# A change to a kernel

A Trainium2 kernel in Tile. Each change is traced through the code before it is run; then its result is given, and at the end why.

## The inputs

From the reference program:

~~~python
D_MODEL = 1024
BATCH = 1
SEQ = 512
DEPTH = 2
CHUNK = 64
Q_BLOCK = 128
EPS = 1e-6
RET_HEADS = 4
RET_DK = 64
RET_DV = 64
RET_THETA = 10000.0
DIFF_HEADS = 4
DIFF_DK = 64
DIFF_DV = 2 * DIFF_DK
ROPE_THETA = 500000.0
ROPE_DIMS = DIFF_DK // 4
GLA_HEADS = 4
GLA_DK = 32
GLA_DV = 64
GLA_RANK = 16
GLA_TAU = 16.0
RET_W = RET_HEADS * RET_DV
DIFF_W = DIFF_HEADS * DIFF_DV
GLA_W = GLA_HEADS * GLA_DV
MIX_WIDTH = RET_W + DIFF_W + GLA_W
IN_SPLITS = (RET_HEADS * RET_DK, RET_HEADS * RET_DK, RET_W, RET_W,
             DIFF_HEADS * 2 * DIFF_DK, DIFF_HEADS * 2 * DIFF_DK, DIFF_W,
             GLA_HEADS * GLA_DK, GLA_HEADS * GLA_DK, GLA_W, GLA_RANK, GLA_W)
IN_WIDTH = sum(IN_SPLITS)
N_EXPERTS = 32
N_GROUPS = 8
EXPERTS_PER_GROUP = N_EXPERTS // N_GROUPS
TOP_K = 2
GROUP_SCORE_K = 2
D_EXPERT = 512
MOE_BLOCK = 256
kernel_name = "hybrid_ret_diff_gla_grouped_moe_adaln"
~~~

The reference program's inputs, by name, type and shape:

~~~text
x: float32 [1, 512, 1024]
c: float32 [1, 1024]
positions: int32 [1, 512]
w_mod: float32 [2, 1024, 6144]
b_mod: float32 [2, 6144]
norm1_g: float32 [2, 1024]
norm2_g: float32 [2, 1024]
w_in: float32 [2, 1024, 3344]
ret_norm_g: float32 [2, 64]
diff_q_g: float32 [2, 64]
diff_k_g: float32 [2, 64]
lam_q1: float32 [2, 64]
lam_k1: float32 [2, 64]
lam_q2: float32 [2, 64]
lam_k2: float32 [2, 64]
diff_sub_g: float32 [2, 128]
gla_w_a2: float32 [2, 16, 128]
gla_b_a: float32 [2, 128]
gla_norm_g: float32 [2, 64]
w_out: float32 [2, 1024, 1024]
router_w: float32 [1024, 32]
router_b: float32 [32]
w_gate: float32 [2, 32, 1024, 512]
w_up: float32 [2, 32, 1024, 512]
w_down: float32 [2, 32, 512, 1024]
~~~

## The kernel

This version passes the check below.

~~~python
import math
from contextlib import ExitStack
import numpy as np
import concourse.bass as bass
import concourse.tile as tile
from concourse.bass import ds
from concourse import mybir
from concourse._compat import with_exitstack
F32 = mybir.dt.float32
F32R = mybir.dt.float32r
I32 = mybir.dt.int32
U8 = mybir.dt.uint8
AF = mybir.ActivationFunctionType
OP = mybir.AluOpType
AX = mybir.AxisListType
ENG = mybir.EngineType
PSUM = bass.MemoryType.PSUM
DEPTH, S, D, NT, KD = 2, 512, 1024, 4, 8
NE, NG, FE = 32, 8, 512
EPS = 1e-6
NEG = -1.0e30
COLS = {"dq": (1024, 512), "dk": (1536, 512), "dv": (2048, 512), "rqk": (0, 512), "rvg": (512, 512),
        "gqkv": (2560, 512), "ga": (3072, 272)}
def _constants():
    c, a = {}, {}
    p = np.arange(128)
    s, t = p[:, None], p[None, :]
    c["ident"] = np.eye(128)
    c["iota"] = np.broadcast_to(np.arange(128.0), (128, 128))
    c["ustrict"] = (s < t)
    c["ones"] = np.ones((128, 128))
    c["gidx"] = np.broadcast_to(8.0 - np.arange(8.0), (128, 8))
    c["eidx"] = np.broadcast_to(32.0 - np.arange(32.0), (128, 32))
    ifr = np.float32(1.0) / (10000.0 ** (np.arange(32) / 32.0)).astype(np.float32)
    ifd = np.float32(1.0) / (500000.0 ** (np.arange(8) / 8.0)).astype(np.float32)
    c["ifreq"] = np.broadcast_to(np.concatenate([ifr, ifd]), (128, 40))
    lg = np.log(1.0 - 2.0 ** (-5.0 - np.arange(4.0)))
    c["rkdec"] = np.exp(lg[None, :] * (127.0 - p[:, None])) * 0.125
    g128 = np.zeros((128, 2))
    q = np.zeros((128, 2, 128))
    for hp in range(2):
        for b in range(2):
            q[b * 64:(b + 1) * 64, hp] = np.exp(lg[2 * hp + b] * (p + 1.0))[None]
            g128[b * 64:(b + 1) * 64, hp] = np.exp(lg[2 * hp + b] * 128.0)
    c["rg128"] = g128
    d = np.exp(lg[:, None, None] * np.abs(t - s)) * ((s // 64) <= (t // 64)) * 0.125
    a["rdec"] = np.stack([np.stack([d[2 * hp + b] for hp in range(2)]) for b in range(2)]).transpose(2, 0, 1, 3)
    a["rqdec"] = q
    w = np.zeros((128, 8, 128))
    for lv in range(7):
        L = 1 << lv
        m = (t // (2 * L)) * 2 * L + L - 1
        w[:, lv] = np.where(t > m, (s > m) & (s <= t), (s > t) & (s <= m))
    w[:, 7] = s <= t
    a["wexp"] = w
    a["wsuf"] = (s > t)
    a["pad"] = np.zeros((128, 128))
    a["dmask"] = np.concatenate([np.zeros((128, 384)), np.where((s < 64) & (t >= 64), NEG, 0.0)], 1)
    def pack(c):
        off, cols, n = {}, [], 0
        for k, v in c.items():
            v = np.ascontiguousarray(np.asarray(v, np.float32).reshape(128, -1))
            off[k] = (n, v.shape[1])
            cols.append(v)
            n += v.shape[1]
        return np.ascontiguousarray(np.concatenate(cols, 1)), off
    masks = [s == t]
    for lv in range(6):
        L = 1 << lv
        masks.append(((s // (2 * L)) == (t // (2 * L))) & ((s // L) != (t // L)))
    masks.append((s < 64) & (t >= 64))
    return pack(c), pack(a), np.ascontiguousarray(np.stack(masks, 1).astype(np.float32).reshape(128, -1))
(CONST, COFF), (CATT, AOFF), MASKS = _constants()
class _Pool:
    count = 0
    def __init__(self, pool):
        self.pool = pool
    def tile(self, shape, dt=F32, tag=None, **kw):
        _Pool.count += 1
        tag = tag or f"u{_Pool.count}"
        return self.pool.tile(shape, dt, tag=tag, name=f"{tag}_{_Pool.count}", **kw)
@with_exitstack
def hybrid_trunk(ctx: ExitStack, tc: tile.TileContext, x, c, positions, w_mod, b_mod, norm1_g, norm2_g, w_in,
                 ret_norm_g, diff_q_g, diff_k_g, lam_q1, lam_k1, lam_q2, lam_k2, diff_sub_g,
                 gla_w_a2, gla_b_a, gla_norm_g, w_out, router_w, router_b, w_gate, w_up, w_down,
                 const, catt, masks, out, dbg=None, depth=DEPTH, ngrp=NG, nslot=17):
    nc = tc.nc
    V, A, G, T, SP = nc.vector, nc.scalar, nc.gpsimd, nc.tensor, nc.sync
    cp = _Pool(ctx.enter_context(tc.tile_pool(name="const", bufs=1)))
    dr = _Pool(ctx.enter_context(tc.tile_pool(name="dram", bufs=1, space=bass.MemoryType.DRAM)))
    big = _Pool(ctx.enter_context(tc.tile_pool(name="big", bufs=nslot)))
    def slot(shape, dt=F32):
        return big.tile(shape, dt, tag="B8")
    def dump(name, ap):
        if dbg and name in dbg:
            SP.dma_start(dbg[name], ap)
    def bcast(src, n, parts=128):
        return bass.AP(tensor=src.tensor, offset=src.offset, ap=[[0, parts], [1, n]])
    def col(src):
        return src.rearrange("(p o) -> p o", o=1)
    K = cp.tile([128, CONST.shape[1]])
    SP.dma_start(K, const)
    X = cp.tile([128, NT, D])
    for i in range(NT):
        SP.dma_start(X[:, i], x[0, i * 128:(i + 1) * 128, :])
    MK = cp.tile([128, 8, 128], U8)
    mf = slot([128, 8, 128])
    A.dma_start(mf, masks.rearrange("p (l t) -> p l t", l=8))
    G.tensor_copy(MK, mf)
    def cst(name):
        o, n = COFF[name]
        return K[:, o:o + n]
    ident = cst("ident")
    one_c = cp.tile([128, 1])
    G.memset(one_c, 1.0)
    ones_r = cp.tile([1, 32])
    G.memset(ones_r, 1.0)
    cc = cp.tile([128, KD])
    A.dma_start(cc, c.rearrange("b (k p) -> p (b k)", p=128))
    posi = cp.tile([128, NT], I32)
    A.dma_start(posi, positions.rearrange("b (i p) -> p (b i)", p=128))
    rw = cp.tile([128, KD, NE])
    A.dma_start(rw, router_w.rearrange("(k p) e -> p k e", p=128))
    rb = cp.tile([128, NE])
    A.dma_start(rb, bcast(router_b, NE))
    gt2b = cp.tile([128, D])
    A.activation(cc, cc, AF.Silu)
    c32 = cp.tile([128, KD, 32])
    V.tensor_copy(c32, cc[:, :, None].to_broadcast([128, KD, 32]))
    RC = cp.tile([128, NT, 40])
    RS = cp.tile([128, NT, 40])
    def rotary_tables(w2):
        posf = w2([128, NT])
        V.tensor_copy(posf, posi)
        ang, k, r, t = [w2([128, NT, 40]) for n in range(4)]
        V.tensor_tensor(ang, posf[:, :, None].to_broadcast([128, NT, 40]),
                        cst("ifreq")[:, None, :].to_broadcast([128, NT, 40]), op=OP.mult)
        c1, c2 = 6.28125, float(np.float32(0.001934051513671875))
        c3 = 2.0 * math.pi - c1 - c2
        magic = 12582912.0
        for dst, ph in ((RS, 0.0), (RC, 0.25)):
            V.tensor_scalar(k, ang, 1.0 / (2.0 * math.pi), ph, op0=OP.mult, op1=OP.add)
            V.tensor_scalar(k, k, magic, None, op0=OP.add)
            V.tensor_scalar(k, k, -magic, None, op0=OP.add)
            V.tensor_scalar(r, k, -c1, None, op0=OP.mult)
            V.tensor_add(r, r, ang)
            for cx in (c2, c3):
                V.tensor_scalar(t, k, -cx, None, op0=OP.mult)
                V.tensor_add(r, r, t)
            if ph:
                V.tensor_scalar(r, r, math.pi / 2.0, None, op0=OP.add)
            V.tensor_scalar(r, r, 3.1415925, -3.1415925, op0=OP.min, op1=OP.max)
            A.activation(dst, r, AF.Sin)
    mods = dr.tile([depth, 6 * D])
    for l in range(depth):
        lam_init = 0.8 - 0.6 * math.exp(-0.3 * l)
        with ExitStack() as ps:
            rt = _Pool(ps.enter_context(tc.tile_pool(name=f"rt{l}", bufs=1)))
            att = ps.enter_context(ExitStack())
            sm = _Pool(att.enter_context(tc.tile_pool(name=f"sm{l}", bufs=1)))
            wk = _Pool(att.enter_context(tc.tile_pool(name=f"wk{l}", bufs=1)))
            pacc = _Pool(att.enter_context(tc.tile_pool(name=f"pacc{l}", bufs=1, space=PSUM)))
            pp = _Pool(att.enter_context(tc.tile_pool(name=f"pp{l}", bufs=1, space=PSUM)))
            ACC = pacc.tile([128, 4, 512])
            def bt():
                return pp.tile([128, 512], tag="t", bufs=2)
            def w4(shape, dt=F32):
                return wk.tile(shape, dt, tag="w4", bufs=4)
            def w2(shape, dt=F32):
                return wk.tile(shape, dt, tag="w2", bufs=8)
            def rsqrt(dst, ms, n):
                t = sm.tile([128, n], tag=f"rs{n}", bufs=2)
                A.activation(t, ms, AF.Ln)
                A.activation(dst, t, AF.Exp, scale=-0.5)
                V.tensor_mul(t, dst, dst)
                V.tensor_mul(t, t, ms)
                V.tensor_scalar(t, t, -0.5, 1.5, op0=OP.mult, op1=OP.add)
                V.tensor_mul(dst, dst, t)
            def mod_group(ml, g):
                br = slot([1, 2048])
                A.dma_start(br, b_mod[ml, g * 2048:(g + 1) * 2048].rearrange("(o n) -> o n", o=1))
                bank = bt()
                for k in range(KD):
                    wm = slot([128, 2048])
                    SP.dma_start(wm, w_mod[ml, k * 128:(k + 1) * 128, g * 2048:(g + 1) * 2048])
                    for j in range(4):
                        T.matmul(bank[32 * j:32 * j + 32, :], c32[:, k, :], wm[:, j * 512:(j + 1) * 512],
                                 start=(k == 0), stop=False)
                for j in range(4):
                    T.matmul(bank[32 * j:32 * j + 32, :], ones_r, br[:, j * 512:(j + 1) * 512], start=False, stop=True)
                mr = w2([128, 512])
                A.copy(mr, bank)
                A.dma_start(mods[ml, g * 2048:(g + 1) * 2048].rearrange("(j f) -> j f", j=4),
                            mr.rearrange("(j r) f -> j r f", j=4)[:, 0])
            if l == 0:
                rotary_tables(w2)
                mod_group(0, 0)
            CA = slot([128, 2048])
            A.dma_start(CA, catt[:, 0:2048])
            CB = slot([128, 2048])
            A.dma_start(CB[:, 0:512], catt[:, 2048:2560])
            gt1b = CB[:, 1024:2048]
            dmask = CB[:, 0:512]
            def catc(name):
                o, n = AOFF[name]
                return CA[:, o:o + n]
            g1 = sm.tile([128, KD])
            A.dma_start(g1, norm1_g[l].rearrange("(k p) -> p k", p=128))
            mgain = sm.tile([128, KD])
            for h in range(2):
                for b in range(2):
                    A.dma_start(mgain[64 * h:64 * h + 64, b:b + 1], col(ret_norm_g[l]))
                    A.dma_start(mgain[64 * h:64 * h + 64, 6 + b:7 + b], col(gla_norm_g[l]))
            dsg = sm.tile([128, 1])
            A.dma_start(dsg, col(diff_sub_g[l]))
            V.tensor_scalar(mgain[:, 2:6], dsg.to_broadcast([128, 4]), 1.0 - lam_init, None, op0=OP.mult)
            qkg = sm.tile([128, 2])
            rg16 = sm.tile([128, 2, 16])
            G.memset(qkg, 1.0)
            for n, gd in enumerate((diff_q_g, diff_k_g)):
                for h in range(2):
                    A.dma_start(qkg[64 * h + 16:64 * h + 64, n:n + 1], col(gd[l, 16:64]))
                A.dma_start(rg16[:, n], bcast(gd[l, 0:16], 16))
            lv = sm.tile([128, 4, 64])
            for n, ld in enumerate((lam_q1, lam_k1, lam_q2, lam_k2)):
                A.dma_start(lv[:, n], bcast(ld[l], 64))
            lt = sm.tile([128, 64])
            ls = sm.tile([128, 2])
            for n in range(2):
                V.tensor_tensor_reduce(out=lt, in0=lv[:, 2 * n], in1=lv[:, 2 * n + 1], scale=1.0, scalar=0.0,
                                       op0=OP.mult, op1=OP.add, accum_out=ls[:, n:n + 1])
            A.activation(ls, ls, AF.Exp)
            lam = sm.tile([128, 1])
            V.tensor_scalar(lam, ls[:, 0:1], ls[:, 1:2], lam_init, op0=OP.subtract, op1=OP.add)
            wa2 = sm.tile([17, 128])
            A.dma_start(wa2[0:16], gla_w_a2[l])
            A.dma_start(wa2[16:17], gla_b_a[l].rearrange("(o n) -> o n", o=1))
            sh1 = sm.tile([128, KD])
            sc1 = sm.tile([128, KD])
            A.dma_start(sh1, mods[l, 0:D].rearrange("(k p) -> p k", p=128))
            A.dma_start(sc1, mods[l, D:2 * D].rearrange("(k p) -> p k", p=128))
            V.scalar_tensor_tensor(sc1, sc1, 1.0, g1, op0=OP.add, op1=OP.mult)
            ss = sm.tile([128, NT])
            for i in range(NT):
                junk = w4([128, D])
                A.activation(junk, X[:, i], AF.Square, accum_out=ss[:, i:i + 1])
            V.tensor_scalar(ss, ss, 1.0 / D, EPS, op0=OP.mult, op1=OP.add)
            rstd = sm.tile([128, NT])
            rsqrt(rstd, ss, NT)
            xn = [slot([128, 2, D]) for _ in range(2)]
            for i in range(NT):
                V.tensor_scalar(xn[i // 2][:, i % 2], X[:, i], rstd[:, i:i + 1], None, op0=OP.mult)
            hhi = [slot([128, 4, 512], F32R) for _ in range(2)]
            hlo = [slot([128, 4, 512], F32R) for _ in range(2)]
            for k in range(KD):
                b = bt()
                for i in range(NT):
                    T.transpose(b[:, i * 128:(i + 1) * 128], xn[i // 2][:, i % 2, k * 128:(k + 1) * 128], ident)
                hf = w2([128, 512])
                V.tensor_scalar(hf, b, sc1[:, k:k + 1], sh1[:, k:k + 1], op0=OP.mult, op1=OP.add)
                A.copy(hhi[k // 4][:, k % 4], hf)
                V.tensor_sub(hlo[k // 4][:, k % 4], hf, hhi[k // 4][:, k % 4])
            def project(src, n, ah, al, done):
                for kh in range(2):
                    raw = slot([128, 4, n])
                    SP.dma_start(raw, src[kh * 512:(kh + 1) * 512].rearrange("(k p) f -> p k f", p=128))
                    for q in range(2):
                        hl = slot([128, 2, 2, n], F32R)
                        hi, lo = hl[:, 0], hl[:, 1]
                        A.copy(hi, raw[:, 2 * q:2 * q + 2])
                        V.tensor_sub(lo, raw[:, 2 * q:2 * q + 2], hi)
                        for i in range(NT):
                            tk = slice(i * 128, (i + 1) * 128)
                            for k in range(2):
                                for n3, (a, w) in enumerate(((ah, hi), (ah, lo), (al, hi))):
                                    T.matmul(ACC[:, i, :n], a[kh][:, 2 * q + k, tk], w[:, k, :],
                                             start=(kh == 0 and q == 0 and k == 0 and n3 == 0),
                                             stop=(kh == 1 and q == 1 and k == 1 and n3 == 2))
                            if kh == 1 and q == 1:
                                done(i, ACC[:, i, :n])
            P = {}
            def in_chunk(name):
                c0, n = COLS[name]
                pt = slot([128, NT, n])
                P[name] = pt
                def done(i, ps_):
                    if i % 2:
                        V.tensor_copy(pt[:, i], ps_)
                    else:
                        A.copy(pt[:, i], ps_)
                project(w_in[l, :, c0:c0 + n], n, hhi, hlo, done)
                dump(f"p_{name}_{l}", pt)
            qkT = {}
            rq = sm.tile([128, NT, 8])
            def diff_prep(n):
                pt = P[("dq", "dk")[n]]
                pf = pt.rearrange("p i n -> p (i n)")
                pg = pf.rearrange("p (g d) -> p g d", d=64)
                sq = slot([128, 2048])
                G.tensor_mul(sq, pf, pf)
                ms = sm.tile([128, NT * 8], tag="dms")
                V.tensor_reduce(ms, sq.rearrange("p (g d) -> p g d", d=64), axis=AX.X, op=OP.add)
                V.tensor_scalar(ms, ms, 1.0 / 64, EPS, op0=OP.mult, op1=OP.add)
                rr = sm.tile([128, NT * 8], tag="drr")
                rsqrt(rr, ms, NT * 8)
                if n == 0:
                    V.tensor_scalar(rq.rearrange("p i g -> p (i g)"), rr, 0.125, None, op0=OP.mult)
                else:
                    V.tensor_tensor(pg, pg, rr[:, :, None].to_broadcast([128, NT * 8, 64]), op=OP.mult)
                xg = w2([128, NT * 8, 16])
                G.tensor_tensor(xg, pg[:, :, 0:16], rg16[:, n][:, None, :].to_broadcast([128, NT * 8, 16]), op=OP.mult)
                tt = w2([128, 2, NT, 8, 8])
                t1, t2 = tt[:, 0], tt[:, 1]
                xv = xg.rearrange("p (i g) d -> p i g d", i=NT)
                pv = pt.rearrange("p i (g d) -> p i g d", d=64)
                cb = RC[:, :, 32:40][:, :, None, :].to_broadcast([128, NT, 8, 8])
                sb = RS[:, :, 32:40][:, :, None, :].to_broadcast([128, NT, 8, 8])
                G.tensor_tensor(t1, xv[:, :, :, 0:8], cb, op=OP.mult)
                G.tensor_tensor(t2, xv[:, :, :, 8:16], sb, op=OP.mult)
                G.tensor_tensor(pv[:, :, :, 0:8], t1, t2, op=OP.subtract)
                G.tensor_tensor(t1, xv[:, :, :, 0:8], sb, op=OP.mult)
                G.tensor_tensor(t2, xv[:, :, :, 8:16], cb, op=OP.mult)
                G.tensor_tensor(pv[:, :, :, 8:16], t1, t2, op=OP.add)
                tT = slot([128, 4, 512])
                for h in range(4):
                    b = bt()
                    for i in range(NT):
                        T.transpose(b[:, i * 128:(i + 1) * 128], pt[:, i, h * 128:(h + 1) * 128], ident)
                    A.activation(tT[:, h], b, AF.Copy, scale=qkg[:, n:n + 1])
                qkT[n] = tT
            def diff_tile(i):
                L = 128 * (i + 1)
                o = pp.tile([128, 512], tag="o", bufs=1)
                for h in range(4):
                    mx = sm.tile([128, 2], tag="mx", bufs=2)
                    nb = sm.tile([128, 2], tag="nb", bufs=2)
                    su = sm.tile([128, 2], tag="su", bufs=2)
                    es = []
                    for cc_ in range(2):
                        s_ps = pp.tile([128, 512], tag="s", bufs=1)
                        r0 = 64 * cc_
                        T.matmul(s_ps[:, :L], qkT[0][r0:r0 + 64, h, i * 128:(i + 1) * 128],
                                 qkT[1][r0:r0 + 64, h, 0:L], start=True, stop=True)
                        e = w2([128, 512])
                        V.tensor_tensor_reduce(out=e[:, :L], in0=s_ps[:, :L], in1=dmask[:, 512 - L:], scale=1.0,
                                               scalar=NEG, op0=OP.add, op1=OP.max, accum_out=mx[:, cc_:cc_ + 1])
                        es.append(e)
                    V.scalar_tensor_tensor(nb, mx, -1.0, rq[:, i, 2 * h:2 * h + 2], op0=OP.mult, op1=OP.mult)
                    for cc_ in range(2):
                        A.activation(es[cc_][:, :L], es[cc_][:, :L], AF.Exp, bias=nb[:, cc_:cc_ + 1],
                                     scale=rq[:, i, 2 * h + cc_:2 * h + cc_ + 1], accum_out=su[:, cc_:cc_ + 1])
                    V.reciprocal(su, su)
                    V.tensor_scalar(es[1][:, :L], es[1][:, :L], su[:, 1:2], lam, op0=OP.mult, op1=OP.mult)
                    V.scalar_tensor_tensor(es[0][:, :L], es[0][:, :L], su[:, 0:1], es[1][:, :L], op0=OP.mult,
                                           op1=OP.subtract)
                    b = bt()
                    for kb in range(i + 1):
                        T.transpose(b[:, kb * 128:(kb + 1) * 128], es[0][:, kb * 128:(kb + 1) * 128], ident)
                    aT = w2([128, 512])
                    A.copy(aT[:, :L], b[:, :L])
                    for kb in range(i + 1):
                        T.matmul(o[:, h * 128:(h + 1) * 128], aT[:, kb * 128:(kb + 1) * 128],
                                 P["dv"][:, kb, h * 128:(h + 1) * 128], start=(kb == 0), stop=(kb == i))
                A.copy(od[:, i], o)
            def ret_prep():
                pt = P["rqk"]
                pv = pt.rearrange("p i (a h d) -> p i (a h) d", a=2, h=4)
                cb = RC[:, :, 0:32][:, :, None, :].to_broadcast([128, NT, 8, 32])
                sb = RS[:, :, 0:32][:, :, None, :].to_broadcast([128, NT, 8, 32])
                rot = slot([128, NT, 512])
                rv_ = rot.rearrange("p i (g d) -> p i g d", d=64)
                ta, tb = w4([128, NT, 8, 32]), w4([128, NT, 8, 32])
                G.tensor_tensor(ta, pv[:, :, :, 0:32], cb, op=OP.mult)
                V.tensor_tensor(tb, pv[:, :, :, 32:64], sb, op=OP.mult)
                V.tensor_tensor(rv_[:, :, :, 0:32], ta, tb, op=OP.subtract)
                ta, tb = w4([128, NT, 8, 32]), w4([128, NT, 8, 32])
                G.tensor_tensor(ta, pv[:, :, :, 0:32], sb, op=OP.mult)
                V.tensor_tensor(tb, pv[:, :, :, 32:64], cb, op=OP.mult)
                V.tensor_tensor(rv_[:, :, :, 32:64], ta, tb, op=OP.add)
                rT = slot([128, 4, 512])
                for blk in range(4):
                    b = bt()
                    for i in range(NT):
                        T.transpose(b[:, i * 128:(i + 1) * 128], rot[:, i, blk * 128:(blk + 1) * 128], ident)
                    A.copy(rT[:, blk], b)
                qk2 = slot([128, 2, 1024])
                qd = qk2[:, 0].rearrange("p (a n) -> p a n", a=2)
                kd = qk2[:, 1].rearrange("p (i n) -> p i n", i=NT)
                G.tensor_tensor(qd.rearrange("p a (i t) -> p a i t", i=NT),
                                rT[:, 0:2].rearrange("p a (i t) -> p a i t", i=NT),
                                catc("rqdec").rearrange("p (a t) -> p a t", a=2)[:, :, None, :].to_broadcast(
                                    [128, 2, NT, 128]), op=OP.mult)
                G.tensor_tensor(kd.rearrange("p i (h d) -> p i h d", h=4),
                                rot[:, :, 256:512].rearrange("p i (h d) -> p i h d", h=4),
                                cst("rkdec")[:, None, :, None].to_broadcast([128, NT, 4, 64]), op=OP.mult)
                st = sm.tile([128, 2, 128], tag="rstate")
                G.memset(st, 0.0)
                return rT, qd, kd, st
            def ret_tile(i, o):
                rT, qd, kd, st = RT
                tsl = slice(i * 128, (i + 1) * 128)
                at = w2([128, 2, 256])
                for hp in range(2):
                    for b in range(2):
                        T.matmul(ACC[:, b, hp * 128:(hp + 1) * 128], rT[64 * b:64 * b + 64, 2 + hp, tsl],
                                 rT[64 * b:64 * b + 64, hp, tsl], start=True, stop=True)
                for b in range(2):
                    V.tensor_tensor(at[:, b], ACC[:, b, 0:256], catc("rdec")[:, b * 256:(b + 1) * 256], op=OP.mult)
                for hp in range(2):
                    if i:
                        T.matmul(o[:, hp * 128:(hp + 1) * 128], qd[:, hp, tsl], st[:, hp, :], start=True, stop=False)
                    for b in range(2):
                        h = 2 * hp + b
                        T.matmul(o[:, h * 64:(h + 1) * 64], at[:, b, hp * 128:(hp + 1) * 128],
                                 P["rvg"][:, i, h * 64:(h + 1) * 64], start=(i == 0), stop=(i == 0 or b == 1))
                if i < NT - 1:
                    kv = pp.tile([128, 512], tag="s", bufs=1)
                    for hp in range(2):
                        T.matmul(kv[:, hp * 128:(hp + 1) * 128], kd[:, i, hp * 128:(hp + 1) * 128],
                                 P["rvg"][:, i, hp * 128:(hp + 1) * 128], start=True, stop=True)
                    for hp in range(2):
                        for b in range(2):
                            r = slice(64 * b, 64 * b + 64)
                            V.scalar_tensor_tensor(st[r, hp, r], st[r, hp, r], cst("rg128")[r, hp:hp + 1],
                                                   kv[r, hp * 128 + 64 * b:hp * 128 + 64 * b + 64],
                                                   op0=OP.mult, op1=OP.add)
            def gla_prep():
                pt = P["gqkv"]
                gaT = w2([32, 512])
                G.memset(gaT, 1.0)
                b = bt()
                for i in range(NT):
                    T.transpose(b[0:16, i * 128:(i + 1) * 128], P["ga"][:, i, 0:16], ident)
                V.tensor_copy(gaT[0:16], b[0:16])
                z = bt()
                for i in range(NT):
                    T.matmul(z[:, i * 128:(i + 1) * 128], gaT[0:17, i * 128:(i + 1) * 128], wa2, start=True, stop=True)
                gx = slot([128, 3, 512])
                la, gT = gx[:, 2].rearrange("p (i d) -> p i d", i=NT), gx[:, 0:2]
                t = w2([128, 512])
                A.activation(t, z, AF.Abs)
                A.activation(t, t, AF.Exp, scale=-1.0)
                A.activation(t, t, AF.Ln, bias=one_c)
                V.tensor_scalar(gx[:, 2], z, 0.0, None, op0=OP.min)
                V.tensor_sub(gx[:, 2], gx[:, 2], t)
                V.tensor_scalar(gx[:, 2], gx[:, 2], 1.0 / 16.0, None, op0=OP.mult)
                for n in range(2):
                    b = bt()
                    for i in range(NT):
                        T.transpose(b[:, i * 128:(i + 1) * 128], pt[:, i, n * 128:(n + 1) * 128], ident)
                    A.activation(gT[:, n], b, AF.Copy, scale=(32.0 ** -0.5 if n == 0 else 1.0))
                st = sm.tile([128, 4, 64], tag="gstate")
                G.memset(st, 0.0)
                return la, gT, st
            def gla_tile(i, o):
                la, gT, st = GT
                tsl = slice(i * 128, (i + 1) * 128)
                F = w4([128, 8, 128])
                Ff = F.rearrange("p a t -> p (a t)")
                for n in range(2):
                    b = bt()
                    T.matmul(b, la[:, i], catc("wexp")[:, n * 512:(n + 1) * 512], start=True, stop=True)
                    A.activation(Ff[:, n * 512:(n + 1) * 512], b, AF.Exp)
                QF, KF = w4([128, 8, 128]), w4([128, 7, 128])
                V.tensor_tensor(QF, F, gT[:, 0, tsl][:, None, :].to_broadcast([128, 8, 128]), op=OP.mult)
                G.tensor_tensor(KF, F[:, 0:7], gT[:, 1, tsl][:, None, :].to_broadcast([128, 7, 128]), op=OP.mult)
                at = w2([128, 4, 128])
                for rnd in range(2):
                    for q in range(4):
                        lvl = rnd * 4 + q
                        for h in range(4):
                            r = slice(32 * h, 32 * h + 32)
                            kk = gT[r, 1, tsl] if lvl == 0 else KF[r, lvl - 1, :]
                            qq = gT[r, 0, tsl] if lvl == 0 else QF[r, lvl - 1, :]
                            T.matmul(ACC[:, h, q * 128:(q + 1) * 128], kk, qq, start=True, stop=True)
                    for q in range(4):
                        lvl = rnd * 4 + q
                        src = ACC[:, :, q * 128:(q + 1) * 128]
                        if lvl == 0:
                            V.tensor_tensor(at, src, ident[:, None, :].to_broadcast([128, 4, 128]), op=OP.mult)
                        else:
                            V.copy_predicated(at, MK[:, lvl, None, :].to_broadcast([128, 4, 128]), src)
                if i:
                    T.matmul(o[:, 256:512], QF[:, 7, :], st.rearrange("p h e -> p (h e)"), start=True, stop=False)
                for h in range(4):
                    T.matmul(o[:, 256 + h * 64:256 + (h + 1) * 64], at[:, h, :],
                             P["gqkv"][:, i, 256 + h * 64:256 + (h + 1) * 64], start=(i == 0),
                             stop=(i == 0 or h == 3))
                if i < NT - 1:
                    b = bt()
                    T.matmul(b[:, 0:128], catc("wsuf"), la[:, i], start=True, stop=True)
                    kx = sm.tile([128, 128], tag="gkx")
                    A.activation(kx, b[:, 0:128], AF.Exp)
                    V.tensor_mul(kx, kx, P["gqkv"][:, i, 128:256])
                    kv = pp.tile([128, 512], tag="s", bufs=1)
                    T.matmul(kv[:, 0:256], kx, P["gqkv"][:, i, 256:512], start=True, stop=True)
                    for h in range(4):
                        r = slice(32 * h, 32 * h + 32)
                        V.scalar_tensor_tensor(st[r, h], st[r, h], F[r, 7, 127:128], kv[r, h * 64:(h + 1) * 64],
                                               op0=OP.mult, op1=OP.add)
            in_chunk("dq")
            diff_prep(0)
            in_chunk("dk")
            diff_prep(1)
            in_chunk("dv")
            od = slot([128, NT, 512])
            diff_tile(0)
            in_chunk("rqk")
            RT = ret_prep()
            diff_tile(1)
            in_chunk("rvg")
            diff_tile(2)
            in_chunk("gqkv")
            diff_tile(3)
            in_chunk("ga")
            GT = gla_prep()
            silus = slot([128, NT, 512])
            A.activation(silus[:, :, 0:256], P["rvg"][:, :, 256:512], AF.Silu)
            A.activation(silus[:, :, 256:512], P["ga"][:, :, 16:272], AF.Silu)
            if l == 0:
                for g in (1, 2):
                    mod_group(0, g)
            A.dma_start(gt1b, bcast(mods[l, 2 * D:3 * D], D))
            A.dma_start(gt2b, bcast(mods[l, 5 * D:6 * D], D))
            m2 = slot([128, 2, D])
            sh2b, m2b = m2[:, 0], m2[:, 1]
            A.dma_start(sh2b, bcast(mods[l, 3 * D:4 * D], D))
            A.dma_start(m2b, bcast(mods[l, 4 * D:5 * D], D))
            g2b = w4([128, D])
            A.dma_start(g2b, bcast(norm2_g[l], D))
            V.scalar_tensor_tensor(m2b, m2b, 1.0, g2b, op0=OP.add, op1=OP.mult)
            mh = [slot([128, 4, 512], F32R) for _ in range(2)]
            ml_ = [slot([128, 4, 512], F32R) for _ in range(2)]
            for i in range(NT):
                o = pp.tile([128, 512], tag="o", bufs=1)
                ret_tile(i, o)
                gla_tile(i, o)
                md = w4([128, D])
                A.copy(md[:, 0:256], o[:, 0:256])
                A.copy(md[:, 768:1024], o[:, 256:512])
                G.tensor_copy(md[:, 256:768], od[:, i])
                dump(f"md_{l}_{i}", md)
                sq = w4([128, D])
                G.tensor_mul(sq, md, md)
                ms = sm.tile([128, 12], tag="oms", bufs=2)
                for c0, n, g0 in ((0, 64, 0), (256, 128, 4), (768, 64, 8)):
                    V.tensor_reduce(ms[:, g0:g0 + 4], sq[:, c0:c0 + 4 * n].rearrange("p (h d) -> p h d", h=4), axis=AX.X,
                                    op=OP.add)
                V.tensor_scalar(ms[:, 4:8], ms[:, 4:8], 0.5, None, op0=OP.mult)
                V.tensor_scalar(ms, ms, 1.0 / 64, EPS, op0=OP.mult, op1=OP.add)
                rr = sm.tile([128, 12], tag="orr", bufs=2)
                rsqrt(rr, ms, 12)
                for c0, n, g0 in ((0, 64, 0), (256, 128, 4), (768, 64, 8)):
                    mv = md[:, c0:c0 + 4 * n].rearrange("p (h d) -> p h d", h=4)
                    V.tensor_tensor(mv, mv, rr[:, g0:g0 + 4, None].to_broadcast([128, 4, n]), op=OP.mult)
                G.tensor_mul(md[:, 0:256], md[:, 0:256], silus[:, i, 0:256])
                G.tensor_mul(md[:, 768:1024], md[:, 768:1024], silus[:, i, 256:512])
                for q in range(2):
                    b = bt()
                    for k in range(4):
                        T.transpose(b[:, k * 128:(k + 1) * 128], md[:, (4 * q + k) * 128:(4 * q + k + 1) * 128], ident)
                    for k in range(4):
                        g_ = mgain[:, 4 * q + k:4 * q + k + 1]
                        d = mh[q][:, k, i * 128:(i + 1) * 128]
                        A.activation(d, b[:, k * 128:(k + 1) * 128], AF.Copy, scale=g_)
                        V.scalar_tensor_tensor(ml_[q][:, k, i * 128:(i + 1) * 128], b[:, k * 128:(k + 1) * 128], g_, d,
                                               op0=OP.mult, op1=OP.subtract)
            for n in range(2):
                cs_ = slice(n * 512, (n + 1) * 512)
                def done(i, ps_):
                    t = w2([128, 512])
                    V.tensor_mul(t, ps_, gt1b[:, cs_])
                    G.tensor_add(X[:, i, cs_], X[:, i, cs_], t)
                project(w_out[l, :, cs_], 512, mh, ml_, done)
            if l == 0 and depth > 1:
                for g in range(3):
                    mod_group(1, g)
            h2h = [slot([128, 2, D], F32R) for _ in range(2)]
            h2l = [slot([128, 2, D], F32R) for _ in range(2)]
            lg = sm.tile([128, NT, NE])
            for i in range(NT):
                dump(f"x1_{l}_{i}", X[:, i])
                s2 = sm.tile([128, 1], tag="s2", bufs=2)
                junk = w4([128, D])
                A.activation(junk, X[:, i], AF.Square, accum_out=s2)
                V.tensor_scalar(s2, s2, 1.0 / D, EPS, op0=OP.mult, op1=OP.add)
                r2 = sm.tile([128, 1], tag="r2", bufs=2)
                rsqrt(r2, s2, 1)
                h2 = w4([128, D])
                V.scalar_tensor_tensor(h2, X[:, i], r2, m2b, op0=OP.mult, op1=OP.mult)
                V.tensor_add(h2, h2, sh2b)
                dump(f"h2_{l}_{i}", h2)
                A.copy(h2h[i // 2][:, i % 2], h2)
                V.tensor_sub(h2l[i // 2][:, i % 2], h2, h2h[i // 2][:, i % 2])
                pl = pp.tile([128, 512], tag="s", bufs=1)
                for q in range(2):
                    b = bt()
                    for k in range(4):
                        T.transpose(b[:, k * 128:(k + 1) * 128], h2[:, (4 * q + k) * 128:(4 * q + k + 1) * 128], ident)
                    hT = w2([128, 4, 128])
                    A.copy(hT.rearrange("p k t -> p (k t)"), b)
                    for k in range(4):
                        T.matmul(pl[:, 0:NE], hT[:, k], rw[:, 4 * q + k], start=(q == 0 and k == 0),
                                 stop=(q == 1 and k == 3))
                V.tensor_copy(lg[:, i], pl[:, 0:NE])
            def rtile(shape=None):
                return sm.tile(shape or [128, NT, NE])
            sc = rtile()
            A.activation(sc, lg, AF.Exp, scale=-1.0)
            V.tensor_scalar(sc, sc, 1.0, None, op0=OP.add)
            V.reciprocal(sc, sc)
            bi = rtile([128, NT, 8, 4])
            bif = bi.rearrange("p i g e -> p i (g e)")
            V.tensor_tensor(bif, sc, rb[:, None, :].to_broadcast([128, NT, NE]), op=OP.add)
            u = [rtile([128, NT, 8]) for n in range(6)]
            V.tensor_tensor(u[0], bi[:, :, :, 0], bi[:, :, :, 1], op=OP.max)
            V.tensor_tensor(u[1], bi[:, :, :, 0], bi[:, :, :, 1], op=OP.min)
            V.tensor_tensor(u[2], bi[:, :, :, 2], bi[:, :, :, 3], op=OP.max)
            V.tensor_tensor(u[3], bi[:, :, :, 2], bi[:, :, :, 3], op=OP.min)
            V.tensor_tensor(u[4], u[0], u[2], op=OP.max)
            V.tensor_tensor(u[5], u[0], u[2], op=OP.min)
            V.tensor_tensor(u[1], u[1], u[3], op=OP.max)
            V.tensor_tensor(u[5], u[5], u[1], op=OP.max)
            V.tensor_add(u[4], u[4], u[5])
            r1 = rtile([128, NT])
            def first_max(dst, vals, idx, n, tmp):
                ib = idx[:, None, :].to_broadcast([128, NT, n])
                V.tensor_reduce(r1, vals, axis=AX.X, op=OP.max)
                V.tensor_tensor(tmp, vals, r1[:, :, None].to_broadcast([128, NT, n]), op=OP.is_equal)
                V.tensor_tensor(tmp, tmp, ib, op=OP.mult)
                V.tensor_reduce(r1, tmp, axis=AX.X, op=OP.max)
                V.tensor_tensor(dst, r1[:, :, None].to_broadcast([128, NT, n]), ib, op=OP.is_equal)
            grp = rtile([128, NT, 8])
            first_max(grp, u[4], cst("gidx"), 8, u[1])
            tmp, oh1, oh2 = rtile(), rtile(), rtile()
            V.tensor_tensor(bi, bi, grp[:, :, :, None].to_broadcast([128, NT, 8, 4]), op=OP.mult)
            V.tensor_scalar(u[0], grp, -NEG, NEG, op0=OP.mult, op1=OP.add)
            V.tensor_tensor(bi, bi, u[0][:, :, :, None].to_broadcast([128, NT, 8, 4]), op=OP.add)
            first_max(oh1, bif, cst("eidx"), NE, tmp)
            V.tensor_scalar(tmp, oh1, NEG, None, op0=OP.mult)
            V.tensor_add(bif, bif, tmp)
            first_max(oh2, bif, cst("eidx"), NE, tmp)
            ws = [rtile([128, NT]) for n in range(3)]
            for n, oh in enumerate((oh1, oh2)):
                V.tensor_mul(tmp, oh, sc)
                V.tensor_reduce(ws[n], tmp, axis=AX.X, op=OP.add)
            V.tensor_add(ws[2], ws[0], ws[1])
            V.reciprocal(ws[2], ws[2])
            gate, spos = rt.tile([128, NT, NE]), rt.tile([128, NT, NG])
            nbi = rt.tile([1, NG + 1], I32)
            for n, oh in enumerate((oh1, oh2)):
                V.tensor_mul(ws[n], ws[n], ws[2])
                V.tensor_tensor(tmp if n else gate, oh, ws[n][:, :, None].to_broadcast([128, NT, NE]), op=OP.mult)
            V.tensor_add(gate, gate, tmp)
            pc = bt()
            for i in range(NT):
                for j in range(i + 1):
                    T.matmul(pc[:, i * NG:(i + 1) * NG], cst("ustrict") if j == i else cst("ones"), grp[:, j],
                             start=(j == 0), stop=(j == i))
            for i in range(NT):
                T.matmul(pc[:, 128:128 + NG], cst("ones"), grp[:, i], start=(i == 0), stop=(i == NT - 1))
            V.scalar_tensor_tensor(spos.rearrange("p i e -> p (i e)"), pc[:, 0:NT * NG], 1.0,
                                   grp.rearrange("p i e -> p (i e)"), op0=OP.add, op1=OP.mult)
            V.tensor_scalar(spos, spos, -1.0, None, op0=OP.add)
            nbf, nbt = rtile([1, NG]), rtile([1, NG])
            V.tensor_scalar(nbf, pc[0:1, 128:128 + NG], 0.5, None, op0=OP.is_gt)
            for j in range(1, NT):
                V.tensor_scalar(nbt, pc[0:1, 128:128 + NG], 128.0 * j + 0.5, None, op0=OP.is_gt)
                V.tensor_add(nbf, nbf, nbt)
            V.tensor_copy(nbi[:, 0:NG], nbf)
            V.tensor_reduce(nbt[:, 0:1], nbf, axis=AX.X, op=OP.max)
            V.tensor_copy(nbi[:, NG:NG + 1], nbt[:, 0:1])
            dump(f"gate_{l}", gate)
            dump(f"spos_{l}", spos)
            dump(f"nb_{l}", nbi)
            att.close()
            wm = _Pool(ps.enter_context(tc.tile_pool(name=f"wm{l}", bufs=2)))
            pm = _Pool(ps.enter_context(tc.tile_pool(name=f"pm{l}", bufs=1, space=PSUM)))
            def pbank(tag, bufs=1, shape=None):
                return pm.tile(shape or [128, 512], tag=tag, bufs=bufs)
            def gather(sp, gx):
                Pt = wm.tile([128, NT, 128], F32R, tag="eP")
                V.tensor_tensor(Pt, cst("iota")[:, None, :].to_broadcast([128, NT, 128]),
                                sp.to_broadcast([128, NT, 128]), op=OP.is_equal)
                xg = wm.tile([128, D], tag="exg", bufs=1)
                for q in range(2):
                    b = pbank("x", 2)
                    for i in range(NT):
                        for n, hh in enumerate((h2h, h2l)):
                            T.matmul(b, Pt[:, i], hh[i // 2][:, i % 2, q * 512:(q + 1) * 512],
                                     start=(i == 0 and n == 0), stop=(i == NT - 1 and n == 1))
                    if q:
                        A.copy(xg[:, q * 512:(q + 1) * 512], b)
                    else:
                        V.tensor_copy(xg[:, q * 512:(q + 1) * 512], b)
                xT = slot([128, 2, KD, 128], F32R)
                for q in range(2):
                    b = pbank("x", 2, [128, 4, 128])
                    for k in range(4):
                        T.transpose(b[:, k], xg[:, (4 * q + k) * 128:(4 * q + k + 1) * 128], ident)
                    A.copy(xT[:, 0, 4 * q:4 * q + 4], b)
                    V.tensor_sub(xT[:, 1, 4 * q:4 * q + 4], b, xT[:, 0, 4 * q:4 * q + 4])
                b = pbank("x", 2, [128, NT, 128])
                for i in range(NT):
                    T.transpose(b[:, i], Pt[:, i].bitcast(F32), ident)
                PT = wm.tile([128, NT, 128], F32R, tag="ePT")
                A.copy(PT, b)
                b = pbank("x", 2)
                for i in range(NT):
                    T.matmul(b[:, 0:4], Pt[:, i].bitcast(F32), gx[:, i], start=(i == 0), stop=(i == NT - 1))
                gc = wm.tile([128, 4], tag="egc")
                V.tensor_copy(gc, b[:, 0:4])
                return xT, PT, gc
            count = [0]
            def split(raw):
                hl = slot([128, 2, 1024], F32R)
                A.copy(hl[:, 0], raw)
                count[0] += 1
                (G if count[0] % 4 == 0 else V).tensor_sub(hl[:, 1], raw, hl[:, 0])
                return hl
            def three(out, a, ka, hl, c0, start, stop):
                for n, (x_, w_) in enumerate(((0, 0), (0, 1), (1, 0))):
                    T.matmul(out, a[:, x_, ka], hl[:, w_, c0:c0 + 512], start=(start and n == 0), stop=(stop and n == 2))
            def expert(e, j, xT, gc, ya):
                ban = []
                for name, wt in (("g", w_gate), ("u", w_up)):
                    acc = pbank(name)
                    ban.append(acc)
                    for q in range(2):
                        raw = slot([128, 4, FE])
                        SP.dma_start(raw, wt[l, ds(e, 1), q * 512:(q + 1) * 512, :].rearrange(
                            "o (k p) f -> p (o k) f", p=128))
                        for r in range(2):
                            hl = split(raw[:, 2 * r:2 * r + 2].rearrange("p k f -> p (k f)"))
                            for k in range(2):
                                kk = 4 * q + 2 * r + k
                                three(acc, xT, kk, hl, k * 512, kk == 0, kk == KD - 1)
                s = wm.tile([128, FE], tag="es", bufs=1)
                A.activation(s, ban[0], AF.Silu)
                u_ = wm.tile([128, FE], tag="eu", bufs=1)
                V.scalar_tensor_tensor(u_, ban[1], gc[:, j:j + 1], s, op0=OP.mult, op1=OP.mult)
                b = pbank("ut", 1, [128, 4, 128])
                for q in range(4):
                    T.transpose(b[:, q], u_[:, q * 128:(q + 1) * 128], ident)
                uT = wm.tile([128, 2, 4, 128], F32R, tag="euT", bufs=1)
                A.copy(uT[:, 0], b)
                V.tensor_sub(uT[:, 1], b, uT[:, 0])
                for q in range(2):
                    raw = slot([128, 2, D])
                    SP.dma_start(raw, w_down[l, ds(e, 1), q * 256:(q + 1) * 256, :].rearrange(
                        "o (k p) f -> p (o k) f", p=128))
                    for r in range(2):
                        hl = split(raw[:, r])
                        for n in range(2):
                            three(ya[:, n], uT, 2 * q + r, hl, n * 512, j == 0 and q == 0 and r == 0,
                                  j == 3 and q == 1 and r == 1)
            def combine(PT, ya, eng):
                yh = slot([128, 2, 2, 512], F32R)
                A.copy(yh[:, 0], ya)
                V.tensor_sub(yh[:, 1], ya, yh[:, 0])
                for i in range(NT):
                    for n in range(2):
                        cs_ = slice(n * 512, (n + 1) * 512)
                        b = pbank("x", 2)
                        for m in range(2):
                            T.matmul(b, PT[:, i], yh[:, m, n], start=(m == 0), stop=(m == 1))
                        t = wm.tile([128, 512], tag="ect")
                        V.tensor_mul(t, b, gt2b[:, cs_])
                        eng.tensor_add(X[:, i, cs_], X[:, i, cs_], t)
            for g in range(ngrp):
                xT, PT, gc = gather(spos[:, :, g:g + 1], gate[:, :, 4 * g:4 * g + 4])
                ya = pbank("y", 1, [128, 2, 512])
                for j in range(4):
                    expert(4 * g + j, j, xT, gc, ya)
                combine(PT, ya, G)
            bound = "a count of at most 512 tokens in blocks of 128"
            nov = nc.values_load(nbi[0:1, NG:NG + 1], min_val=0, max_val=4, skip_runtime_bounds_check_because=bound)
            with tc.If(nov > 1):
                with tc.For_i(0, NG, 1) as g:
                    nb = nc.values_load(nbi[0:1, ds(g, 1)], min_val=0, max_val=4,
                                        skip_runtime_bounds_check_because=bound)
                    with tc.If(nb > 1):
                        sp = wm.tile([128, NT, 1], tag="espx")
                        gx = wm.tile([128, NT, 4], tag="egx")
                        V.tensor_copy(sp, spos[:, :, ds(g, 1)])
                        V.tensor_copy(gx, gate[:, :, ds(g * 4, 4)])
                        with tc.For_i(1, nb, 1):
                            V.tensor_scalar(sp, sp, -128.0, None, op0=OP.add)
                            xT, PT, gc = gather(sp, gx)
                            ya = pbank("y", 1, [128, 2, 512])
                            for j in range(4):
                                expert(g * 4 + j, j, xT, gc, ya)
                            combine(PT, ya, V)
            dump(f"xo_{l}", X)
    for i in range(NT):
        SP.dma_start(out[0, i * 128:(i + 1) * 128, :], X[:, i])
_INS = ["x", "c", "positions", "w_mod", "b_mod", "norm1_g", "norm2_g", "w_in", "ret_norm_g", "diff_q_g", "diff_k_g",
        "lam_q1", "lam_k1", "lam_q2", "lam_k2", "diff_sub_g", "gla_w_a2", "gla_b_a", "gla_norm_g", "w_out",
        "router_w", "router_b", "w_gate", "w_up", "w_down"]
_OUTS = [((1, S, D), "float32")]
def kernel(**inputs):
    import concourse.bacc as _bacc
    import concourse.tile as _tile
    from concourse import mybir as _mybir
    from concourse.bass_utils import run_bass_kernel_spmd as _run
    nc = _bacc.Bacc("TRN2", target_bir_lowering=False, num_devices=1)
    given = [(n, np.ascontiguousarray(inputs[n])) for n in _INS] + [("const", CONST), ("catt", CATT), ("masks", MASKS)]
    arrays, args = {}, []
    for name, a in given:
        arrays[f"in_{name}_dram"] = a
        args.append(nc.dram_tensor(f"in_{name}_dram", a.shape, _mybir.dt.from_np(a.dtype), kind="ExternalInput").ap())
    for i, (shape, dtype) in enumerate(_OUTS):
        dt = _mybir.dt.from_np(np.dtype(dtype))
        args.append(nc.dram_tensor(f"out_{i}_dram", shape, dt, kind="ExternalOutput").ap())
    with _tile.TileContext(nc) as tc:
        hybrid_trunk(tc, *args)
    r = _run(nc, [arrays], core_ids=[0])
    return r.results[0]["out_0_dram"]
~~~

## The check

Each version is built for the chip and then run in the instruction-level simulator with its race detector on. The run must end, and the outputs must be finite and agree with the reference within bounds. A version can fail by a data race, a semaphore race, a deadlock, NaN or inf, wrong values, a read of memory that it has not written, or a refusal by the build. The simulator fills memory that was never written with NaN and refuses most reads of bytes that still belong to an earlier tile. Tile gives a tile its slot at its first write; tiles of one tag take their slots in the order in which the code first writes them, while other ready work may be reordered; a deadlock over slots is found when the kernel is built.

## Change 1, to the kernel above

~~~diff
--- before.py
+++ after.py
@@ -83,7 +83,7 @@
 def hybrid_trunk(ctx: ExitStack, tc: tile.TileContext, x, c, positions, w_mod, b_mod, norm1_g, norm2_g, w_in,
                  ret_norm_g, diff_q_g, diff_k_g, lam_q1, lam_k1, lam_q2, lam_k2, diff_sub_g,
                  gla_w_a2, gla_b_a, gla_norm_g, w_out, router_w, router_b, w_gate, w_up, w_down,
-                 const, catt, masks, out, dbg=None, depth=DEPTH, ngrp=NG, nslot=17):
+                 const, catt, masks, out, dbg=None, depth=DEPTH, ngrp=NG, nslot=14, nhl=3):
     nc = tc.nc
     V, A, G, T, SP = nc.vector, nc.scalar, nc.gpsimd, nc.tensor, nc.sync
     cp = _Pool(ctx.enter_context(tc.tile_pool(name="const", bufs=1)))
@@ -91,6 +91,8 @@
     big = _Pool(ctx.enter_context(tc.tile_pool(name="big", bufs=nslot)))
     def slot(shape, dt=F32):
         return big.tile(shape, dt, tag="B8")
+    def piece(shape):
+        return big.tile(shape, F32R, tag="H8", bufs=nhl)
     def dump(name, ap):
         if dbg and name in dbg:
             SP.dma_start(dbg[name], ap)
@@ -265,7 +267,7 @@
                     raw = slot([128, 4, n])
                     SP.dma_start(raw, src[kh * 512:(kh + 1) * 512].rearrange("(k p) f -> p k f", p=128))
                     for q in range(2):
-                        hl = slot([128, 2, 2, n], F32R)
+                        hl = piece([128, 2, 2, n])
                         hi, lo = hl[:, 0], hl[:, 1]
                         A.copy(hi, raw[:, 2 * q:2 * q + 2])
                         V.tensor_sub(lo, raw[:, 2 * q:2 * q + 2], hi)
@@ -296,10 +298,12 @@
                 pt = P[("dq", "dk")[n]]
                 pf = pt.rearrange("p i n -> p (i n)")
                 pg = pf.rearrange("p (g d) -> p g d", d=64)
-                sq = slot([128, 2048])
-                G.tensor_mul(sq, pf, pf)
                 ms = sm.tile([128, NT * 8], tag="dms")
-                V.tensor_reduce(ms, sq.rearrange("p (g d) -> p g d", d=64), axis=AX.X, op=OP.add)
+                for q in range(2):
+                    sq = w4([128, 1024])
+                    G.tensor_mul(sq, pf[:, q * 1024:(q + 1) * 1024], pf[:, q * 1024:(q + 1) * 1024])
+                    V.tensor_reduce(ms[:, 16 * q:16 * q + 16], sq.rearrange("p (g d) -> p g d", d=64), axis=AX.X,
+                                    op=OP.add)
                 V.tensor_scalar(ms, ms, 1.0 / 64, EPS, op0=OP.mult, op1=OP.add)
                 rr = sm.tile([128, NT * 8], tag="drr")
                 rsqrt(rr, ms, NT * 8)
@@ -367,16 +371,15 @@
                 pv = pt.rearrange("p i (a h d) -> p i (a h) d", a=2, h=4)
                 cb = RC[:, :, 0:32][:, :, None, :].to_broadcast([128, NT, 8, 32])
                 sb = RS[:, :, 0:32][:, :, None, :].to_broadcast([128, NT, 8, 32])
-                rot = slot([128, NT, 512])
-                rv_ = rot.rearrange("p i (g d) -> p i g d", d=64)
-                ta, tb = w4([128, NT, 8, 32]), w4([128, NT, 8, 32])
-                G.tensor_tensor(ta, pv[:, :, :, 0:32], cb, op=OP.mult)
-                V.tensor_tensor(tb, pv[:, :, :, 32:64], sb, op=OP.mult)
-                V.tensor_tensor(rv_[:, :, :, 0:32], ta, tb, op=OP.subtract)
-                ta, tb = w4([128, NT, 8, 32]), w4([128, NT, 8, 32])
-                G.tensor_tensor(ta, pv[:, :, :, 0:32], sb, op=OP.mult)
-                V.tensor_tensor(tb, pv[:, :, :, 32:64], cb, op=OP.mult)
-                V.tensor_tensor(rv_[:, :, :, 32:64], ta, tb, op=OP.add)
+                rot = pt
+                x1, x2 = pv[:, :, :, 0:32], pv[:, :, :, 32:64]
+                tp = [w4([128, NT, 8, 32]) for _ in range(4)]
+                G.tensor_tensor(tp[0], x1, cb, op=OP.mult)
+                V.tensor_tensor(tp[1], x2, sb, op=OP.mult)
+                G.tensor_tensor(tp[2], x1, sb, op=OP.mult)
+                V.tensor_tensor(tp[3], x2, cb, op=OP.mult)
+                V.tensor_tensor(x1, tp[0], tp[1], op=OP.subtract)
+                V.tensor_tensor(x2, tp[2], tp[3], op=OP.add)
                 rT = slot([128, 4, 512])
                 for blk in range(4):
                     b = bt()
@@ -514,9 +517,8 @@
             diff_tile(3)
             in_chunk("ga")
             GT = gla_prep()
-            silus = slot([128, NT, 512])
-            A.activation(silus[:, :, 0:256], P["rvg"][:, :, 256:512], AF.Silu)
-            A.activation(silus[:, :, 256:512], P["ga"][:, :, 16:272], AF.Silu)
+            for gt in (P["rvg"][:, :, 256:512], P["ga"][:, :, 16:272]):
+                A.activation(gt, gt, AF.Silu)
             if l == 0:
                 for g in (1, 2):
                     mod_group(0, g)
@@ -553,8 +555,8 @@
                 for c0, n, g0 in ((0, 64, 0), (256, 128, 4), (768, 64, 8)):
                     mv = md[:, c0:c0 + 4 * n].rearrange("p (h d) -> p h d", h=4)
                     V.tensor_tensor(mv, mv, rr[:, g0:g0 + 4, None].to_broadcast([128, 4, n]), op=OP.mult)
-                G.tensor_mul(md[:, 0:256], md[:, 0:256], silus[:, i, 0:256])
-                G.tensor_mul(md[:, 768:1024], md[:, 768:1024], silus[:, i, 256:512])
+                G.tensor_mul(md[:, 0:256], md[:, 0:256], P["rvg"][:, i, 256:512])
+                G.tensor_mul(md[:, 768:1024], md[:, 768:1024], P["ga"][:, i, 16:272])
                 for q in range(2):
                     b = bt()
                     for k in range(4):
@@ -713,7 +715,7 @@
                 return xT, PT, gc
             count = [0]
             def split(raw):
-                hl = slot([128, 2, 1024], F32R)
+                hl = piece([128, 2, 1024])
                 A.copy(hl[:, 0], raw)
                 count[0] += 1
                 (G if count[0] % 4 == 0 else V).tensor_sub(hl[:, 1], raw, hl[:, 0])
~~~

### Trace

1. Hunks in order.
 - Signature: `nslot` 17 to 14, new `nhl=3`.
 - `piece` adds tag "H8" in pool `big`, F32R, 3 slots.
 - `project`: `hl` moves from B8 to H8, shape [128,2,2,n].
 - `diff_prep`: the B8 tile `sq` becomes two w4 tiles [128,1024]; `ms` is reduced in halves.
 - `ret_prep`: `rot` becomes `pt` itself; four w4 products, then two writes in place.
 - `silus` is gone; Silu is written over `P["rvg"][:, :, 256:512]` and `P["ga"][:, :, 16:272]`.
 - The gating multiplies read those two tiles.
 - `split`: `hl` moves from B8 to H8, [128,2,1024].

2. Space. A B8 slot is 2048 fp32 = 8 KiB. The old total is 17 × 8 = 136 KiB. The new one is 14 × 8 + 3 × 8, with H8 at most 2·2·512·4 = 8192 bytes, again 136 KiB. The w4 tag keeps 4 slots of 4096 bytes: `sq` is 1024·4 and each `tp` is 4·8·32·4 = 4096. No growth. A `bufs` below the pool's own is also used by `tag="exg", bufs=1` in a pool of 2.

3. Do 3 H8 slots suffice? In `project` each `hl` is written by `A.copy(hi, ...)` and `V.tensor_sub(lo, ...)`, and last read by the matmuls of the same q. In `expert` each `hl` is last read by `three` before the next `split`. At any first write no earlier `hl` has a later reader in the code, so one slot would do. Closed.

4. Do 14 B8 slots suffice? In straight code, a tile waits for ever only if 14 others were first written before it and each has a use at or after its first write. Count by first write. `mf` and group 0 of `mod_group` finish early (`br` plus one `wm` at a time). Then CA, CB = 2, `xn` 4, `hhi` and `hlo` 8; `xn` ends with the transposes, leaving 6. The dq chunk: raw 7, then raw ends at its last `tensor_sub` before `done` first writes `pt`: dq 7. `qkT[0]` is 8, dq ends: 7. The dk chunk: raw 8, dk 8, `qkT[1]` 9, dk ends: 8. dv gives 9 and `od`, first written at the end of `diff_tile(0)`, 10.

5. The rqk chunk: raw 11, then rqk 11. In `ret_prep` rqk now stays live through `kd`: rT 12, qk2 13. After `kd`, rqk ends: 12. The rvg chunk: raw 13, rvg 13. The gqkv chunk: raw kh=0 makes 14; raw kh=1 needs the slot of kh=0, whose last reader is the q=1 `V.tensor_sub(lo, ...)`, before it in the code. That split needs only H8. The pt of gqkv then takes the slot of raw kh=1, whose last reader precedes `done(0)`. Total 14: CA, CB, four h tiles, two qkT, dv, od, rT, qk2, rvg, gqkv.

6. Is the next raw, for ga, blocked with all 14 held? `diff_tile(3)` stands before `in_chunk("ga")`, takes only w2, sm and PSUM tiles and writes an `od` it already has. After it both qkT and dv are free: 11. Raw makes 12, ga 12, and the four h tiles end: 8. `gx` is 9. In `mod_group(0, g)` `br` is 10 and each `wm` is 11, with room for four in flight. m2 is 10 after that.

7. The mixing loop at i=0 first writes mh[0] 11, ml_[0] 12, mh[1] 13, ml_[1] 14. Held: CA, CB, od, rT, qk2, rvg, gqkv, ga, gx, m2 and these four, exactly 14. No other B8 tile is first written until the raw of the `w_out` projection, which follows i=3 in the code; by then CA, od, rT, qk2, rvg, gqkv, ga and gx are free, leaving 6. A prefetched raw cannot overtake ml_[1], as one tag is served in the order of the code. Closed with no spare slot.

8. Later phases. `mod_group(1, g)`: m2 + br + wm = 3. h2h and h2l with m2: 5. Experts: h2h, h2l 4, xT 5, raw 6, and yh 5 or 6. The dynamic body of the overflow loop holds the same. Layer 1 repeats steps 4 to 7 with the h2 tiles finished. Closed.

9. w4 order. `sq` of each half has one writer and one reader, both before the next tile. In `ret_prep` four tiles are held together and 4 slots exist; the earlier w4 tiles (`junk`, `sq`) have all their readers before tp[0]. tp[3] is written before anything that needs a fifth. Next comes `g2b`, after the six rotation instructions. In `gla_tile` F, QF, KF and then `md` are as they were. Closed.

10. `diff_prep` values. `pf` has 2048 columns, 32 groups of 64. q=0 covers columns 0..1023, groups 0..15, into `ms[:, 0:16]`; q=1 covers 1024..2047 into `ms[:, 16:32]`. All 32 columns are written before `V.tensor_scalar(ms, ms, ...)`. `sq` is [128,1024], viewed as [128,16,64], matching the 16 outputs. GpSimd reads and writes SBUF only.

11. In-place rotation. Does any product read a half already rotated? tp[0]=x1·cos, tp[1]=x2·sin, tp[2]=x1·sin, tp[3]=x2·cos all stand before the write of x1. The GpSimd reads of x1 and the VectorE write are different engines; the write needs tp[0] from GpSimd and must also follow the read for tp[2]. That last one is a write after read, which the tile access history tracks as a dependency, so a wait exists. The writes are tp[0]−tp[1] into x1 and tp[2]+tp[3] into x2: the old formula. The transposes and `kd` then read `rot = pt` with shape [128,4,512], like the old `rot`. No one reads the unrotated rqk later; `ret_tile` takes rT, qd, kd.

12. Silu in place. Do later readers need the raw columns? `ret_tile` reads rvg at `h * 64` up to 256 and `hp * 128` up to 256, below the overwritten 256:512. `gla_prep` transposes `P["ga"][:, i, 0:16]`, below 16. Nothing else reads the gates. Input and output access patterns are identical, elementwise and the same dtype; `A.activation(ls, ls, AF.Exp)` has the same form. The loop runs once per layer, so no gate is passed through Silu twice. The old `silus[:, i, 0:256]` and `[256:512]` map to `P["rvg"][:, i, 256:512]` and `P["ga"][:, i, 16:272]`, each 256 wide and in the right order. `gt` hides no name in use: `gt1b`, `gt2b` and `GT` are distinct.

13. Engines and PSUM. No PSUM tile, bank or matmul flag changes. New GpSimd operands (`sq`, tp[0], tp[2], gates) are all SBUF, consistent with the rule of the Trainium skill's PSUM page that GpSimd never touches PSUM. The rotated halves are x1 and x2 at the same partitions, so all two-input VectorE instructions start in one quadrant. H8 tiles carry F32R through the same `A.copy` and `tensor_sub` as before.

14. Weighing. The riskiest point is B8 filled to exactly 14, in the gqkv chunk and at ml_[1]. The first is released by `diff_tile(3)` standing before `in_chunk("ga")`, the second is followed by no B8 first write before the loop ends. The riskiest access is the VectorE write into x1 behind GpSimd's read for tp[2], closed by the dependency on the shared tile. No fault was found; the forecast is a pass, with a miscounted slot as the remaining risk.

Verdict before the run: it passes the check (chance of passing: 88 in 100).

### Result

The version passed the check.

## Why change 1 passed

A near version deadlocked:

~~~text
DeadlockException: Deadlock detected!
Tile B8_345_1875 (needed by I-2006, InstTensorScalarPtr from kernel.py::568) is waiting for a slot of tag 'B8' of pool 'big' (bufs=13); all of that tag's slots are held by B8_120_792, B8_170_1011, B8_175_1036, B8_214_1139, B8_258_1362, B8_312_1723, B8_317_1745, B8_33_197, B8_340_1866, B8_342_1872, B8_343_1873, B8_344_1874, B8_34_199.
Tile o_403_2293 (needed by I-2301, InstMatmult from kernel.py::413) is waiting for a slot of tag 'o' of pool 'pp0' (bufs=1); all of that tag's slots are held by o_384_2153.
[cut]
~~~

From that version to this one (the hunks that bear on the fault; 2 others are left out):

~~~diff
--- before.py
+++ after.py
@@ -84,5 +84,5 @@
                  ret_norm_g, diff_q_g, diff_k_g, lam_q1, lam_k1, lam_q2, lam_k2, diff_sub_g,
                  gla_w_a2, gla_b_a, gla_norm_g, w_out, router_w, router_b, w_gate, w_up, w_down,
-                 const, catt, masks, out, dbg=None, depth=DEPTH, ngrp=NG, nslot=13, nhl=4):
+                 const, catt, masks, out, dbg=None, depth=DEPTH, ngrp=NG, nslot=14, nhl=3):
     nc = tc.nc
     V, A, G, T, SP = nc.vector, nc.scalar, nc.gpsimd, nc.tensor, nc.sync
@@ -517,7 +518,6 @@
             in_chunk("ga")
             GT = gla_prep()
-            silus = slot([128, NT, 512])
-            A.activation(silus[:, :, 0:256], P["rvg"][:, :, 256:512], AF.Silu)
-            A.activation(silus[:, :, 256:512], P["ga"][:, :, 16:272], AF.Silu)
+            for gt in (P["rvg"][:, :, 256:512], P["ga"][:, :, 16:272]):
+                A.activation(gt, gt, AF.Silu)
             if l == 0:
                 for g in (1, 2):
@@ -556,6 +556,6 @@
                     mv = md[:, c0:c0 + 4 * n].rearrange("p (h d) -> p h d", h=4)
                     V.tensor_tensor(mv, mv, rr[:, g0:g0 + 4, None].to_broadcast([128, 4, n]), op=OP.mult)
-                G.tensor_mul(md[:, 0:256], md[:, 0:256], silus[:, i, 0:256])
-                G.tensor_mul(md[:, 768:1024], md[:, 768:1024], silus[:, i, 256:512])
+                G.tensor_mul(md[:, 0:256], md[:, 0:256], P["rvg"][:, i, 256:512])
+                G.tensor_mul(md[:, 768:1024], md[:, 768:1024], P["ga"][:, i, 16:272])
                 for q in range(2):
                     b = bt()
~~~

The tightest place is the first write of `ml_[1]` in the mixing loop at i=0. B8 then carries CA, CB, `od`, `rT`, `qk2`, rvg, gqkv, ga, `gx`, `m2`, `mh[0]`, `mh[1]`, `ml_[0]` and `ml_[1]`: 14 tiles. Each is still needed: the later mixing trips read CA, `od`, `rT`, `qk2`, rvg, gqkv, ga and `gx`, the `w_out` projection reads CB's `gt1b` and the four outputs, and the second norm after it reads `m2`. `nslot=14` gives exactly that many.

The near version has `nslot=13, nhl=4`. Its message names 13 holders and B8_345_1875 waiting, needed by I-2006, an InstTensorScalarPtr. By creation order that tile is `ml_[1]`; B8_342_1872 to B8_344_1874 are the other three outputs and B8_340_1866 is `m2`. There `silus` held a slot and ga was already free. Here Silu in place removes `silus` but keeps ga alive, so demand at this point stays 14. The signature decides it: one slot moved from H8 to B8, with the 17 × 8 KiB total unchanged. H8 at 3 is safe, since every piece has its last reader before the next piece's first write.

The deciding rule, from the stated slot behaviour and the message, is that a tile takes a slot at its first write and waits while all slots of its tag are held, here by tiles with pending readers. The rotation in place is sound because all four products stand before the write of `x1`.

The trace in hindsight. The forecast was right. Step 7 decided it: "exactly 14" at `ml_[1]`, the tile on which the near version with 13 slots stuck. Step 5 counts 14 already in the gqkv chunk, in code order. The near version got past that chunk with 13 slots, likely because `diff_tile(3)`, which needs nothing from gqkv, was scheduled ahead and freed both `qkT` tiles and dv; so the mixing loop is the peak that binds. The pass settles the doubts over three H8 slots, the rotation in place and Silu over the gates for this check only; a chip run is not run.

To carry over. When slots move between tags and buffers are reused in place, recount the live tiles at each first write of a tag. An in-place write can remove one tile and lengthen another's life, leaving the peak unchanged.
